# A change to a kernel

A Trainium2 kernel in Tile. Each change is traced through the code before it is run; then its result is given, and at the end why.

## The inputs

From the reference program:

~~~python
D_MODEL = 1024
BATCH = 1
SEQ = 256
DEPTH = 1
MIX_DIM = D_MODEL
HEAD_DIM = 64
ATTN_DIM = MIX_DIM // 2
N_ATTN_HEADS = ATTN_DIM // HEAD_DIM
POOL_DIM = MIX_DIM - ATTN_DIM
POOL_WINDOWS = (2, 4, 8, 16)
N_POOL_GROUPS = len(POOL_WINDOWS)
POOL_GROUP_DIM = POOL_DIM // N_POOL_GROUPS
Q_BLOCK = 128
IN_DIM = POOL_DIM + 3 * ATTN_DIM + N_ATTN_HEADS
N_EXPERT_GROUPS = 4
EXPERTS_PER_GROUP = 8
TOP_K = 2
D_EXPERT = D_MODEL // 2
PLE_DIM = 256
EPS = 1e-6
kernel_name = "hybrid_pool_fox_hmoe_ple"
_drawn_inputs = setup_inputs
def setup_inputs(seed: int = 0) -> dict:
    key = jax.random.key(seed)
    ks = jax.random.split(key, 24)
    L, D, H = DEPTH, D_MODEL, N_ATTN_HEADS
    G, E, F = N_EXPERT_GROUPS, EXPERTS_PER_GROUP, D_EXPERT
    nrm = lambda k, shape, fan_in: jax.random.normal(k, shape, jnp.float32) * (fan_in ** -0.5)
    gain = lambda k, shape: 1.0 + 0.02 * jax.random.normal(k, shape, jnp.float32)
    return {
        "x": jax.random.normal(ks[0], (BATCH, SEQ, D), jnp.float32),
        "p": jax.random.normal(ks[1], (L, BATCH, SEQ, PLE_DIM), jnp.float32),
        "g_mix": gain(ks[2], (L, D)),
        "w_in": nrm(ks[3], (L, D, IN_DIM), D),
        "b_f": jnp.linspace(1.0, 4.0, H, dtype=jnp.float32)[None, :] + 0.1 * jax.random.normal(ks[4], (L, H), jnp.float32),
        "w_pool": nrm(ks[5], (L, N_POOL_GROUPS, POOL_GROUP_DIM, POOL_GROUP_DIM), POOL_GROUP_DIM),
        "s_pool": gain(ks[6], (L, POOL_DIM)),
        "w_out": nrm(ks[7], (L, MIX_DIM, D), MIX_DIM),
        "g_ffn": gain(ks[8], (L, D)),
        "w_grp": nrm(ks[9], (L, D, G), D),
        "b_grp": 0.01 * jax.random.normal(ks[10], (L, G), jnp.float32),
        "w_rt": nrm(ks[11], (L, D, G * E), D),
        "b_rt": 0.01 * jax.random.normal(ks[12], (L, G * E), jnp.float32),
        "w_e_gate": nrm(ks[13], (L, G, E, D, F), D),
        "w_e_up": nrm(ks[14], (L, G, E, D, F), D),
        "w_e_down": nrm(ks[15], (L, G, E, F, D), F),
        "g_ple": gain(ks[16], (L, D)),
        "w_ple_gate": nrm(ks[17], (L, D, D), D),
        "w_ple_proj": nrm(ks[18], (L, PLE_DIM, D), PLE_DIM),
        "g_final": gain(ks[19], (D,)),
    }
def setup_inputs(seed=0):
    import zlib
    import numpy as np
    out = dict(_drawn_inputs(seed))
    spreads = {}
    factors = {'s_pool': 2.706,
     'b_grp': 8.0,
     'b_rt': 17.559,
     'g_ple': 64.0,
     'g_final': 8.009,
     'g_ffn': 3.869}
    for name, (base, spread) in spreads.items():
        noise = np.random.default_rng([zlib.crc32(name.encode()), seed]).standard_normal(out[name].shape)
        drawn = base * np.exp(spread * noise) if base else spread * noise
        out[name] = __import__('jax').numpy.asarray(drawn.astype(out[name].dtype))
    for name, factor in factors.items():
        out[name] = (out[name] * factor).astype(out[name].dtype)
    return out
~~~

## The kernel

This version passes the check below. Parts that the changes do not touch are left out, as marked.

~~~python
from contextlib import ExitStack
import concourse.bass as bass
import concourse.tile as tile
from concourse import mybir
from concourse.masks import make_identity
from concourse._compat import with_exitstack
F32 = mybir.dt.float32
F32R = mybir.dt.float32r
BF = mybir.dt.bfloat16
I32 = mybir.dt.int32
U32 = mybir.dt.uint32
AF = mybir.ActivationFunctionType
ALU = mybir.AluOpType
AX = mybir.AxisListType
PSUM = bass.MemoryType.PSUM
NEG = -1.0e30
EPS = 1e-6
WINDOWS = (2, 4, 8, 16)
@with_exitstack
def layer_kernel(ctx, tc, x, p, g_mix, w_in, b_f, w_pool, s_pool, w_out, g_ffn, w_grp, b_grp,
                 w_rt, b_rt, w_e_gate, w_e_up, w_e_down, g_ple, w_ple_gate, w_ple_proj, g_final, out):
    nc = tc.nc
    T, D = 256, 1024
    HD = 64
    NE, CAP = 32, 32
    const = ctx.enter_context(tc.tile_pool(name="const", bufs=1))
    big = ctx.enter_context(tc.tile_pool(name="big", bufs=1))
    wk = ctx.enter_context(tc.tile_pool(name="wk", bufs=1))
    st = ctx.enter_context(tc.tile_pool(name="st", bufs=1))
    psA = ctx.enter_context(tc.tile_pool(name="psA", bufs=2, space=PSUM))
    psB = ctx.enter_context(tc.tile_pool(name="psB", bufs=4, space=PSUM))
    def acc(name):
        return psA.tile([128, 512], F32, tag="acc", name=name)
    def tb_(name):
        return psA.tile([128, 512], F32, tag="t", name=name)
    def bankB(name):
        return psB.tile([128, 512], F32, tag="b", name=name)
    def region(i, name, dt=F32):
        return big.tile([128, 2048], dt, tag=f"R{i}", name=name)
    def halves(ids, name, rows):
        ts = [big.tile([128, 1024], F32, tag=f"R{i}", name=f"{name}{z}")
              .rearrange("p (k c) -> p k c", k=rows // 2) for z, i in enumerate(ids)]
        return ts, lambda r: ts[r // (rows // 2)][:, r % (rows // 2), :]
    def quarter(i, name, dt=F32):
        return big.tile([128, 1024], dt, tag=f"Q{i}", name=name)
    X = big.tile([128, 2, D], F32, tag="X", name="X")
    x_v = x[0].rearrange("(b p) d -> p b d", p=128)
    win_v = w_in[0].rearrange("(p k) c -> p k c", k=8)
    def by_cols(i, name, c0):
        ws = []
        for ch in range(2):
            w = region(i + ch, f"{name}{ch}").rearrange("p (k c) -> p k c", k=8)
            nc.sync.dma_start(w, win_v[:, :, c0 + 256 * ch:c0 + 256 * ch + 256])
            ws.append(w)
        return ws
    w_v = [t for kh in range(2) for t in halves((f"{8 + kh}a", f"{8 + kh}b"), f"w_v{kh}", 4)[0]]
    def load_v(k2):
        nc.sync.dma_start(w_v[k2], win_v[:, 2 * k2:2 * k2 + 2, 1536:2048])
    gm = const.tile([128, 8], F32, name="gm")
# ... lines 60 to 69 left out
    rows = const.tile([1, 44], F32, name="rows")
# ... lines 71 to 74 left out
    BD = region(7, "BD")
# ... lines 76 to 78 left out
    gf = const.tile([128, 8], F32, name="gf")
    nc.sync.dma_start(gf, g_ffn[0].rearrange("(p k) -> p k", k=8))
    gfn = const.tile([128, 2, 4], F32, name="gfn")
    nc.sync.dma_start(gfn, g_ffn[0].rearrange("(h p k) -> p h k", h=2, k=4))
    gp = const.tile([128, 4, 2], F32, name="gp")
    nc.sync.dma_start(gp, g_ple[0].rearrange("(q p k) -> p q k", q=4, k=2))
    wr = const.tile([128, 2, 4, 36], F32, name="wr")
# ... lines 86 to 94 left out
    ident = const.tile([128, 128], F32, name="ident")
    make_identity(nc, ident)
    ones = const.tile([128, 128], F32, name="ones")
    nc.gpsimd.memset(ones, 1.0)
    def rsqrt_steps(dst, sa, sb, name):
        t = st.tile([128, 3], F32, tag="rs", bufs=3, name=name)
# ... lines 101 to 119 left out
    def run(*steps):
        steps = list(steps)
        while steps:
            steps = [g for g in steps if next(g, run) is not run]
    def rsqrt(*args):
        run(rsqrt_steps(*args))
    def sumsq(dst, src, name):
        junk = wk.tile([128, src.shape[1]], BF, tag="b", bufs=2, name=name)
        return nc.scalar.activation(junk, src, AF.Square, scale=D ** -0.5, accum_out=dst)
    def split(dst, src, parts=1):
        a = src.shape[1] if len(src.shape) == 3 else 1
        hi, lo = (dst[:, z * 1024:(z + 1) * 1024].rearrange("p (a b) -> p a b", a=a) for z in range(2))
        if a == 1:
            hi, lo = hi[:, 0, :], lo[:, 0, :]
        for i in range(parts):
            n = src.shape[1] // parts
            r = slice(i * n, (i + 1) * n)
            nc.scalar.copy(hi[:, r], src[:, r])
            nc.vector.tensor_tensor(lo[:, r], src[:, r], hi[:, r].bitcast(F32), op=ALU.subtract)
        return hi, lo
# ... lines 140 to 142 left out
    POOL_ORDER = (3, 2, 1, 0)
# ... lines 144 to 150 left out
    def split_upto(n):
        while nsplit[0] < min(n, len(pieces)):
            i = nsplit[0]
            nm, src = pieces[i]
            ready[nm] = split(region(2 + i % 3, "sp_" + nm, F32R), src, 2 if i == 0 else 1)
            nsplit[0] += 1
    ident_bf = const.tile([128, 128], BF, tag="bf0", name="ident_bf")
    nc.gpsimd.tensor_copy(ident_bf, ident)
    triu = const.tile([128, 128], F32, name="triu")
    nc.gpsimd.affine_select(triu, ones, pattern=[[1, 128]], compare_op=ALU.is_ge, fill=0.0,
                            base=0, channel_multiplier=-1)
    negm = const.tile([128, 128], BF, tag="bf1", name="negm")
# ... lines 163 to 166 left out
    rsel = const.tile([128, 4], F32, name="rsel")
    for s in range(4):
        nc.vector.tensor_reduce(rsel[:, s:s + 1], id4[:, :, s, :], axis=AX.XY, op=ALU.add)
    rone = const.tile([128, 1], F32, name="rone")
    nc.vector.tensor_add(rone, rsel[:, 1:2], rsel[:, 3:4])
    hsel = const.tile([128, 2, 4], F32, name="hsel")
    hone = const.tile([128, 2], F32, name="hone")
# ... lines 174 to 178 left out
    iou = const.tile([128, 32], U32, name="iou")
    nc.gpsimd.iota(iou, pattern=[[1, 32]], base=0, channel_multiplier=0)
    slot1 = const.tile([128, 32], F32, name="slot1")
    nc.gpsimd.iota(slot1, pattern=[[1, 32]], base=1, channel_multiplier=0,
                   allow_small_or_imprecise_dtypes=True)
    grev = const.tile([128, 4], F32, name="grev")
# ... lines 185 to 187 left out
    ramp = const.tile([128, 4, 16], F32, name="ramp")
# ... lines 189 to 195 left out
    in_order = ExitStack()
    in_order.enter_context(tc.manual_schedule(engines={mybir.EngineType.PE, mybir.EngineType.DVE,
                                                       mybir.EngineType.Activation}))
    aTh = region(0, "aTh", F32R).rearrange("p (k t) -> p k t", k=8)
    aTl = region(1, "aTl", F32R).rearrange("p (k t) -> p k t", k=8)
    def x_transposes(tb, kh):
        pt = (tb_ if kh else acc)(f"at{tb}{kh}")
        for k4 in range(4):
            nc.tensor.transpose(pt[:, k4 * 128:(k4 + 1) * 128], X[:, tb, 4 * kh + k4::8], ident)
        return pt.rearrange("p (k t) -> p k t", k=4), wk.tile([128, 4, 128], F32, tag="a", bufs=3, name=f"a32{tb}{kh}")
    def x_gain(ats, tb, kh):
        pt, a32 = ats[tb, kh]
        nc.vector.tensor_tensor(a32, pt, gm[:, 4 * kh:4 * kh + 4, None].to_broadcast([128, 4, 128]), op=ALU.mult)
    def x_split(ats, tb, kh, eng=nc.vector):
        r = (slice(None), slice(4 * kh, 4 * kh + 4), slice(tb * 128, (tb + 1) * 128))
        nc.scalar.copy(aTh[r], ats[tb, kh][1])
        eng.tensor_tensor(aTl[r], ats[tb, kh][1], aTh[r].bitcast(F32), op=ALU.subtract)
    def mm3(o, l, r, first, last):
        for i, (a, b) in enumerate(((l[0], r[0]), (l[0], r[1]), (l[1], r[0]))):
            nc.tensor.matmul(o, lhsT=a, rhs=b, start=first and i == 0, stop=last and i == 2)
    ps_v = [bankB(f"ps_v{tb}") for tb in range(2)]
    def v_step(k2, tb):
        wh, wl = ready[f"v{k2}"]
        ts = slice(tb * 128, (tb + 1) * 128)
        for kk in range(2):
            k = 2 * k2 + kk
            mm3(ps_v[tb], (aTh[:, k, ts], aTl[:, k, ts]), (wh[:, kk, :], wl[:, kk, :]), k == 0, k == 7)
# ... lines 223 to 241 left out
    r1 = const.tile([128, 2], F32, name="r1")
    ss1 = st.tile([128, 2], F32, name="ss1")
# ... lines 244 to 256 left out
    V = big.tile([128, 1024], F32, tag="R5a", name="V").rearrange("p (b c) -> p b c", b=2)
    U = big.tile([128, 1024], F32, tag="R5b", name="U").rearrange("p (m t) -> p m t", m=4)
    for tb in range(2):
        nc.scalar.activation(V[:, tb, :], ps_v[tb], AF.Copy, scale=r1[:, tb:tb + 1])
    psf = tb_("ps_f")
    for k in range(8):
        for i, a in enumerate((aTh, aTl)):
            nc.tensor.matmul(psf[0:16, :T], lhsT=wfs[:, k].rearrange("p z c -> p (z c)"), rhs=a[:, k, :],
                             start=k == 0 and i == 0, stop=k == 7 and i == 1)
    psb = tb_("ps_b")
    nc.tensor.matmul(psb[:, :44], lhsT=ones[0:1, :], rhs=rows, start=True, stop=True)
    split_upto(6)
    dg = wk.tile([128, 2, 128], F32, tag="k", bufs=3, name="dg")
    for tb in range(2):
        nc.vector.tensor_scalar(dg[:, tb, :], ident, r1[:, tb:tb + 1], None, op0=ALU.mult)
    fT = wk.tile([16, T], F32, tag="k", bufs=3, name="fT")
    nc.vector.tensor_copy(fT, psf[0:16, :T])
    bB = const.tile([128, 44], F32, name="bB")
    nc.vector.tensor_copy(bB, psb[:, :44])
    QK = region(6, "QK").rearrange("p (z m t) -> p z m t", z=2, m=4)
    qT, kT = QK[:, 0], QK[:, 1]
    def feature_block(nm, m):
        ps = bankB(f"ps_{nm}{m}")
        wh, wl = ready[f"{nm}{m}"]
        for k in range(8):
            mm3(ps[:, :T], (wh[:, k, :], wl[:, k, :]), (aTh[:, k, :], aTl[:, k, :]), k == 0, k == 7)
        split_upto(nsplit[0] + 1)
        return ps
    def evacuate(ps, dst, m, scl=1.0):
        nc.vector.scalar_tensor_tensor(dst[:, m, :], ps[:, :T], scl, rB, op0=ALU.mult, op1=ALU.mult)
    cTh = [quarter(z, f"cTh{z}", F32R).rearrange("p (m t) -> p m t", m=4) for z in range(2)]
    cTl = [quarter(2, "cTl0", F32R).rearrange("p (m t) -> p m t", m=4)]
    def pool_group(g):
        u, src = U[:, g, :], U[:, g, :]
        for lv in range(g + 1):
            n = 1 << lv
            dst = BD[:, 512 + 256 * (lv % 2):768 + 256 * (lv % 2)]
            nc.gpsimd.tensor_copy(dst[:, 0:n], src[:, 0:n])
            nc.gpsimd.tensor_tensor(dst[:, n:T], src[:, n:T], src[:, 0:T - n], op=ALU.add)
            src = dst
        nc.gpsimd.tensor_tensor(src[:, 0:16], src[:, 0:16], ramp[:, g, :], op=ALU.mult)
        nc.gpsimd.tensor_scalar(src, src, 1.0 / WINDOWS[g], None, op0=ALU.mult)
        nc.gpsimd.tensor_tensor(u, src, u, op=ALU.subtract)
    def pool_map(g):
        ps = bankB(f"ps_y{g}")
        nc.tensor.matmul(ps[:, :T], lhsT=wpl[:, g, :], rhs=U[:, g, :], start=True, stop=True)
        nc.scalar.activation(cTh[0][:, g, :], ps[:, :T], AF.Copy, scale=sp[:, g:g + 1])
        nc.vector.scalar_tensor_tensor(cTl[0][:, g, :], ps[:, :T], sp[:, g:g + 1],
                                       cTh[0][:, g, :].bitcast(F32), op0=ALU.mult, op1=ALU.subtract)
    ps = [feature_block("u", POOL_ORDER[i]) for i in range(2)]
    pss = tb_("ps_s")
    nc.tensor.transpose(pss[:, 0:4], sprow, ident[0:4, 0:4])
    psr = tb_("ps_r")
    for tb in range(2):
        nc.tensor.matmul(psr[:, tb * 128:(tb + 1) * 128], lhsT=ones, rhs=dg[:, tb, :], start=True, stop=True)
    rB = wk.tile([128, T], F32, tag="k", bufs=3, name="rB")
    nc.vector.tensor_copy(rB, psr[:, :T])
    sp = const.tile([128, 4], F32, name="sp")
# ... lines 315 to 318 left out
    LF = wk.tile([128, 2, 4, 32], F32, tag="k", bufs=3, name="LF")
    nc.gpsimd.memset(LF, 0.0)
    warm = st.tile([1, 1], F32, name="warm")
    psz = tb_("ps_z")
    for tb in range(2):
        for z in range(2):
            nc.tensor.matmul(psz[:, tb * 8:tb * 8 + 8], lhsT=fT[:, tb * 128:(tb + 1) * 128],
                             rhs=ident[0:16, 8 * z:8 * z + 8], start=z == 0, stop=z == 1)
    fz = st.tile([128, 2, 8], F32, name="fz")
    for tb in range(2):
        nc.vector.scalar_tensor_tensor(fz[:, tb, :], psz[:, tb * 8:tb * 8 + 8], r1[:, tb:tb + 1],
                                       bB[:, 0:8], op0=ALU.mult, op1=ALU.add)
    fe = st.tile([128, 2, 8], F32, name="fe")
    nc.vector.scalar_tensor_tensor(fe, fz, -1.0, fz, op0=ALU.mult, op1=ALU.min)
    fm = st.tile([128, 2, 8], F32, name="fm")
# ... lines 334 to 349 left out
    evacuate(ps, qT, 0, HD ** -0.5)
    psc = tb_("ps_c")
    LFm = LF.rearrange("p b r j -> p b (r j)")
    nc.tensor.matmul(psc[:, 0:128], lhsT=LFm[:, 0, :], rhs=triu, start=True, stop=True)
    nc.tensor.matmul(psc[:, 128:256], lhsT=LFm[:, 0, :], rhs=ones, start=True, stop=False)
    nc.tensor.matmul(psc[:, 128:256], lhsT=LFm[:, 1, :], rhs=triu, start=False, stop=True)
    chi = wk.tile([128, T], F32R, tag="k", bufs=3, name="chi")
# ... lines 357 to 360 left out
    def bias_rows(name, tag, hi, lo, one):
        c = wk.tile([128, T], F32R, tag=tag, name=name)
        nc.vector.tensor_scalar(cpart, clo, lo, one, op0=ALU.mult, op1=ALU.add)
        nc.vector.scalar_tensor_tensor(c, chi, hi, cpart, op0=ALU.mult, op1=ALU.add)
        return c
# ... lines 366 to 373 left out
    def scores(hp):
        S = [acc(f"S{2 * hp + s}") for s in range(2)]
        for c0, n, q0 in ((0, 128, 0), (128, 256, 128)):
# ... lines 377 to 389 left out
        for s in range(2):
            nmx = st.tile([128, 2], F32, tag="nmx", bufs=4, name=f"nmx{2 * hp + s}")
# ... lines 392 to 394 left out
        for s in range(2):
            Pm = wk.tile([128, 384], F32, tag="a", bufs=3, name=f"P{2 * hp + s}")
            rsum = st.tile([128, 2], F32, tag="rsum", bufs=4, name=f"rsum{2 * hp + s}")
# ... lines 398 to 403 left out
        for s in range(2):
            Pm = Ps[s]
            rinv = st.tile([128, 2], F32, tag="rinv", bufs=4, name=f"rinv{2 * hp + s}")
# ... lines 407 to 410 left out
    def p_transposes(hp, Ps):
        pts = []
        for s in range(2):
            pt = tb_(f"pt{2 * hp + s}")
            for b in range(3):
                nc.tensor.transpose(pt[:, b * 128:(b + 1) * 128], Ps[s][:, b * 128:(b + 1) * 128], ident)
            PT = wk.tile([128, 384], F32, tag="b", bufs=2, name=f"PT{2 * hp + s}")
            nc.scalar.copy(PT, pt[:, :384])
            pts.append(PT)
        return pts
    def values(hp, pts):
        if hp == 0:
            cTl.append(big.tile([128, 1024], F32R, tag="R5b", name="cTl1").rearrange("p (m t) -> p m t", m=4))
        po = tb_(f"pv{hp}")
        for c0, ps_, first, last in ((0, (0, 0), True, True), (128, (0, 1), True, False),
                                     (128, (1, 2), False, True)):
# ... lines 427 to 434 left out
    def out_proj(m, tbs=(0, 1), dhs=(0, 1)):
        if not po:
            po.extend(bankB(f"po{i}") for i in range(4))
        wh, wl = ready[f"o{m}"]
        for tb in tbs:
            ts = slice(tb * 128, (tb + 1) * 128)
            l = (cTh[m // 4][:, m % 4, ts], cTl[m // 4][:, m % 4, ts])
            for dh in dhs:
                ds = slice(dh * 512, (dh + 1) * 512)
                mm3(po[2 * tb + dh], l, (wh[:, ds], wl[:, ds]), m == 0, m == 7)
        if m < 5:
            split_upto(nsplit[0] + 1)
# ... lines 447 to 453 left out
    PT_ = p_transposes(0, Ps)
    for hp in range(1, 4):
# ... lines 456 to 458 left out
        PT_ = p_transposes(hp, Ps)
# ... lines 460 to 466 left out
    ones_bf = const.tile([128, 128], BF, tag="bf0", name="ones_bf")
    nc.gpsimd.tensor_copy(ones_bf, ones)
    triu_bf = const.tile([128, 128], BF, tag="bf1", name="triu_bf")
    nc.gpsimd.tensor_copy(triu_bf, triu)
    ss2 = st.tile([128, 2, 2], F32, name="ss2")
    r2 = const.tile([128, 2], F32, name="r2")
    L = st.tile([128, 2, 36], F32, name="L")
    gmx = st.tile([128, 2], F32, name="gmx")
    goh = st.tile([128, 2, 4], F32, name="goh")
    gfi = st.tile([128, 2], F32, name="gfi")
    ML = st.tile([128, 2, 32], F32, name="ML")
    tv = st.tile([128, 2, 8], F32, name="tv")
    ti = st.tile([128, 2, 8], U32, name="ti")
    oh = st.tile([128, 2, 2, 32], BF, name="oh")
    sel = st.tile([128, 2, 32], F32, name="sel")
    pm = ML
    oq0 = wk.tile([128, 2, 128], F32, tag="c0", name="oq0")
    orr0 = wk.tile([128, 2, 128], F32, tag="c1", name="or0")
    selr = st.tile([128, 4], F32, name="selr")
    tTs, psls, pcss, g0 = {}, {}, {}, {}
    def chunk(tb, dh, k):
        return X[:, tb, dh * 512 + k:(dh + 1) * 512:4]
    def add_mixed(tb, dh, eng=nc.vector):
        xs = X[:, tb, dh * 512:(dh + 1) * 512]
        eng.tensor_tensor(xs, xs, po[2 * tb + dh], op=ALU.add)
    def square_half(tb, dh):
        sumsq(ss2[:, tb, dh:dh + 1], X[:, tb, dh * 512:(dh + 1) * 512], f"sq2{tb}{dh}")
    def half_transposes(tb, dh):
        pt = tb_(f"tt{tb}{dh}")
        for k in range(4):
            nc.tensor.transpose(pt[:, k * 128:(k + 1) * 128], chunk(tb, dh, k), ident)
        if dh == 0:
            tTs[tb] = quarter(0, f"tT{tb}").rearrange("p (h k t) -> p h k t", h=2, k=4)
        nc.scalar.copy(tTs[tb][:, dh], pt.rearrange("p (k t) -> p k t", k=4))
    def half_logits(tb, dh):
        if dh == 0:
            psls[tb] = acc(f"ps_l{tb}")
        for k in range(4):
            nc.tensor.matmul(psls[tb][:, 0:36], lhsT=tTs[tb][:, dh, k, :], rhs=wr[:, dh, k, :],
                             start=dh == 0 and k == 0, stop=dh == 1 and k == 3)
    def norm2(tb):
        return rsqrt_steps(r2[:, tb:tb + 1], ss2[:, tb, 0:1], ss2[:, tb, 1:2], f"r2{tb}")
    def choose_group(tb):
        t1 = slice(tb, tb + 1)
        nc.vector.scalar_tensor_tensor(L[:, tb, :], psls[tb][:, 0:36], r2[:, t1], bB[:, 8:44],
                                       op0=ALU.mult, op1=ALU.add)
        nc.vector.tensor_reduce(gmx[:, t1], L[:, tb, 0:4], axis=AX.X, op=ALU.max)
        nc.vector.scalar_tensor_tensor(goh[:, tb, :], L[:, tb, 0:4], gmx[:, t1], grev,
                                       op0=ALU.is_equal, op1=ALU.mult)
        nc.vector.tensor_reduce(gfi[:, t1], goh[:, tb, :], axis=AX.X, op=ALU.max)
        nc.vector.scalar_tensor_tensor(ML[:, tb, :].rearrange("p (g e) -> p g e", g=4),
                                       goh[:, tb, :, None].to_broadcast([128, 4, 8]), gfi[:, t1],
                                       L[:, tb, 4:36].rearrange("p (g e) -> p g e", g=4),
                                       op0=ALU.subtract, op1=ALU.add)
    def choose_experts(tb):
        nc.vector.max(tv[:, tb, :], ML[:, tb, :])
        nc.vector.max_index(ti[:, tb, :], tv[:, tb, :], ML[:, tb, :])
        nc.vector.tensor_tensor(oh[:, tb], ti[:, tb, 0:2, None].to_broadcast([128, 2, 32]),
                                iou[:, None, :].to_broadcast([128, 2, 32]), op=ALU.is_equal)
    def slots(dst, tb, e0, n):
        nc.vector.tensor_tensor(dst.rearrange("p (e s) -> p e s", e=n),
                                pm[:, tb, e0:e0 + n, None].to_broadcast([128, n, 32]),
                                slot1[:, None, :].to_broadcast([128, n, 32]), op=ALU.is_equal)
    def count(tb):
        pcs = pcss[tb] = acc(f"ps_cs{tb}")
        parts = [(triu_bf, tb)] + ([(ones_bf, 0)] if tb else [])
        for n, (l, b) in enumerate(parts):
            for j in range(2):
                nc.tensor.matmul(pcs[:, 0:32], lhsT=l, rhs=oh[:, b, j, :], start=n == 0 and j == 0,
                                 stop=n == len(parts) - 1 and j == 1)
    def first_slots(tb):
        e4 = lambda t: t.rearrange("p (e s) -> p e s", e=4)
        nc.vector.tensor_add(sel[:, tb, :], oh[:, tb, 0, :], oh[:, tb, 1, :])
        yield
        nc.vector.tensor_scalar(selr, sel[:, tb, 0:4], r2[:, tb:tb + 1], None, op0=ALU.mult)
        yield
        nc.vector.tensor_tensor(e4(oq0[:, tb, :]), pcss[tb][:, 0:4, None].to_broadcast([128, 4, 32]),
                                slot1[:, None, :].to_broadcast([128, 4, 32]), op=ALU.is_equal)
        yield
        nc.vector.tensor_tensor(e4(orr0[:, tb, :]), e4(oq0[:, tb, :]),
                                selr[:, :, None].to_broadcast([128, 4, 32]), op=ALU.mult)
    def all_slots(tb):
        nc.vector.tensor_tensor(pm[:, tb, :], pcss[tb][:, 0:32], sel[:, tb, :], op=ALU.mult)
        slots(oq0[:, tb, :], tb, 0, 4)
    def first_gather(tb, ks):
        for k in ks:
            if k not in g0:
                g0[k] = tb_(f"g0{k}") if k in (4, 5) else bankB(f"g0{k}")
            nc.tensor.matmul(g0[k][:, 0:128], lhsT=X[:, tb, k::8], rhs=orr0[:, tb, :],
                             start=tb == 0, stop=tb == 1)
    def first_gain(ks):
        for k in ks:
            if k % 2:
                nc.scalar.activation(xgs[0][:, k, :], g0[k][:, 0:128], AF.Copy, scale=gf[:, k:k + 1])
            else:
                nc.vector.tensor_scalar(xgs[0][:, k, :], g0[k][:, 0:128], gf[:, k:k + 1], None, op0=ALU.mult)
    def out_half(tb, dh, ms):
        for m in ms:
            out_proj(m, (tb,), (dh,))
# ... lines 566 to 591 left out
    run(norm2(1), first_slots(0))
    first_gather(0, range(6))
    choose_group(1)
    choose_experts(1)
    count(1)
    run(first_slots(1))
    first_gather(1, range(4))
    xgs, sws = {}, {}
    xgs[0] = quarter(0, "xg0").rearrange("p (k s) -> p k s", k=8)
    first_gain(range(4))
    for tb in range(2):
        all_slots(tb)
    ngm = st.tile([128, 2], F32, name="ngm")
    nc.gpsimd.tensor_scalar(ngm, gmx, -1.0, None, op0=ALU.mult)
    gex = st.tile([128, 2, 4], F32, name="gex")
    gsum = st.tile([128, 2], F32, name="gsum")
    for tb in range(2):
        nc.scalar.activation(gex[:, tb, :], L[:, tb, 0:4], AF.Exp, bias=ngm[:, tb:tb + 1],
                             accum_out=gsum[:, tb:tb + 1])
    dv = st.tile([128, 2], F32, name="dv")
    nc.gpsimd.tensor_tensor(dv, tv[:, :, 1], tv[:, :, 0], op=ALU.subtract)
    nc.scalar.activation(dv, dv, AF.Exp)
    nc.scalar.activation(warm, dv[0:1, 0:1], AF.Silu)
    comb = st.tile([128, 2, 32], F32, name="comb")
    combf = st.tile([128, 2, 32], F32, name="combf")
    ovi = st.tile([1, 1], I32, name="ovi")
    def combine_weights():
        gw = st.tile([128, 2], F32, name="gw")
        nc.vector.reciprocal(gw, gsum)
        w1 = st.tile([128, 2], F32, name="w1")
        nc.vector.tensor_scalar(w1, dv, 1.0, None, op0=ALU.add)
        nc.vector.reciprocal(w1, w1)
        nc.vector.tensor_mul(w1, w1, gw)
        w2 = st.tile([128, 2], F32, name="w2")
        nc.vector.tensor_mul(w2, w1, dv)
        nc.vector.tensor_tensor(comb, oh[:, :, 0, :], w1[:, :, None].to_broadcast([128, 2, 32]), op=ALU.mult)
        nc.vector.tensor_tensor(combf, oh[:, :, 1, :], w2[:, :, None].to_broadcast([128, 2, 32]), op=ALU.mult)
        nc.vector.tensor_add(comb, comb, combf)
    def check_capacity():
        pct = acc("ps_ct")
        for n in range(4):
            nc.tensor.matmul(pct[:, 0:32], lhsT=ones_bf, rhs=oh[:, n // 2, n % 2, :], start=n == 0, stop=n == 3)
        cmx = st.tile([128, 1], F32, name="cmx")
        nc.vector.tensor_reduce(cmx, pct[:, 0:32], axis=AX.X, op=ALU.max)
        fit = st.tile([128, 1], F32, name="fit")
        nc.vector.tensor_scalar(fit, cmx, float(CAP), None, op0=ALU.is_le)
        nc.vector.tensor_scalar(ovi, cmx[0:1, :], float(CAP), None, op0=ALU.is_gt)
        nc.vector.tensor_scalar(combf, comb, fit, None, op0=ALU.mult)
    wg_v = w_e_gate[0].rearrange("g e (p k) f -> (g e) p k f", k=8)
    wu_v = w_e_up[0].rearrange("g e (p k) f -> (g e) p k f", k=8)
    wd_v = w_e_down[0].rearrange("g e (c p) d -> (g e) p c d", p=128)
    queue = [("8a", "8b"), ("9a", "9b"), 10, 11, 12, 13, 14, 15, 0, 1, 7, 16, 17, 6, 18, 19, 2, 3, 4, ("5a", "5b")]
    def stream(name, src):
        i = queue.pop(0)
        rows = src.shape[1]
        if isinstance(i, tuple):
            ts, row = halves(i, name, rows)
            for z, t in enumerate(ts):
                nc.sync.dma_start(t, src[:, z * rows // 2:(z + 1) * rows // 2, :])
            return i, row
        w = region(i, name).rearrange("p (k c) -> p k c", k=rows)
        nc.sync.dma_start(w, src)
        return i, lambda r: w[:, r, :]
    def whole_region():
        return queue.pop(next(n for n, i in enumerate(queue) if not isinstance(i, tuple)))
    first = [None, None]
    def load_first(z):
        t = quarter(3 - z, f"w_first{z}").rearrange("p (k f) -> p k f", k=2)
        nc.sync.dma_start(t, wg_v[0, :, 2 * z:2 * z + 2, :])
        first[z] = t
    def load_last():
# ... lines 663 to 673 left out
        return gu, dn
    def load_pair(pi):
        if pi == NE // 2 - 1:
            return load_last()
        es = (2 * pi, 2 * pi + 1)
        gu, dn, used = {}, {}, []
        for kh in range(2):
            for nm, v in (("g", wg_v), ("u", wu_v)):
                for j, e in enumerate(es):
                    if (nm, e, kh) == ("g", 0, 0):
                        load_first(0)
                        gu[nm, j, kh] = lambda r: first[r // 2][:, r % 2, :]
                        continue
                    i, gu[nm, j, kh] = stream(f"w{nm}{e}{kh}", v[e, :, 4 * kh:4 * kh + 4, :])
                    used.append(i)
                    if (nm, e, kh) == ("u", 3, 0):
                        load_first(1)
        for ch in range(2):
            for j, e in enumerate(es):
                i, dn[j, ch] = stream(f"wd{e}{ch}", wd_v[e, :, 2 * ch:2 * ch + 2, :])
                used.append(i)
        if pi == 0:
            used[0:2] = [("8a", "9a"), ("8b", "9b")]
        queue.extend(used)
        return gu, dn
    def one_hots(q):
        oq = wk.tile([128, 2, 128], F32, tag="c0", name=f"oq{q}")
        orr = wk.tile([128, 2, 128], F32, tag="c1", name=f"or{q}")
        for tb in range(2):
            slots(oq[:, tb, :], tb, 4 * q, 4)
            nc.vector.tensor_scalar(orr[:, tb, :], oq[:, tb, :], r2[:, tb:tb + 1], None, op0=ALU.mult)
        return oq, orr
    def gather(q, kh, orr):
        if q not in xgs:
            t = quarter((0, 2)[q % 2], f"xg{q}") if q <= ZQ + 1 else late_rows[:, (q % 2) * 1024:(q % 2 + 1) * 1024]
            xgs[q] = t.rearrange("p (k s) -> p k s", k=8)
        xg = xgs[q]
        pg = tb_(f"pgx{q}{kh}")
        for k4 in range(4):
            for tb in range(2):
                nc.tensor.matmul(pg[:, k4 * 128:(k4 + 1) * 128], lhsT=X[:, tb, 4 * kh + k4::8],
                                 rhs=orr[:, tb, :], start=tb == 0, stop=tb == 1)
        nc.vector.tensor_tensor(xg[:, 4 * kh:4 * kh + 4, :], pg.rearrange("p (k t) -> p k t", k=4),
                                gf[:, 4 * kh:4 * kh + 4, None].to_broadcast([128, 4, 128]), op=ALU.mult)
    def scatter_weights(q, oq):
        oc = wk.tile([128, 2, 128], F32, tag="c2", name=f"oc{q}")
        for tb in range(2):
            nc.vector.tensor_tensor(oc[:, tb, :].rearrange("p (e s) -> p e s", e=4),
                                    oq[:, tb, :].rearrange("p (e s) -> p e s", e=4),
                                    combf[:, tb, 4 * q:4 * q + 4, None].to_broadcast([128, 4, 32]), op=ALU.mult)
        pw = tb_(f"sw{q}p")
        for tb in range(2):
            nc.tensor.transpose(pw[:, tb * 128:(tb + 1) * 128], oc[:, tb, :], ident)
        sw = wk.tile([128, 2, 128], F32, tag="k", bufs=3, name=f"sw{q}")
        nc.scalar.copy(sw, pw[:, :256].rearrange("p (b t) -> p b t", b=2))
        sws[q] = sw
    pair_w = load_pair(0)
    def gate_up(pi, kh, gu, pg):
        xg = xgs[pi // 2]
        for k in range(4 * kh, 4 * kh + 4):
            for c in range(4):
                j = c % 2
                sl = 64 * (pi % 2) + 32 * j
                nc.tensor.matmul(pg[32 * c:32 * c + 32, :], lhsT=xg[:, k, sl:sl + 32],
                                 rhs=gu["gu"[c // 2], j, kh](k % 4), start=k == 0, stop=k == 7,
                                 tile_position=(0, 32 * c))
    def hidden(pi, pg):
        act = wk.tile([128, 512], F32, tag="a", bufs=3, name=f"act{pi}")
        nc.scalar.activation(act[64:128, :], pg[0:64, :], AF.Silu)
        nc.vector.tensor_mul(act[64:128, :], act[64:128, :], pg[64:128, :])
        return act
    def hidden_transposes(pi, act):
        pa = tb_(f"pa{pi}")
        for c in range(4):
            nc.tensor.transpose(pa[:, c * 64:(c + 1) * 64], act[64:128, c * 128:(c + 1) * 128],
                                ident[64:128, 64:128])
        at = wk.tile([128, 4, 64], F32, tag="b", bufs=2, name=f"at{pi}")
        nc.vector.tensor_copy(at, pa[:, :256].rearrange("p (c s) -> p c s", c=4))
        return at
    def down(pi, act, dn):
        at = hidden_transposes(pi, act)
        pd = acc(f"pd{pi}")
        for c in range(4):
            for gI in range(4):
                j, dh = gI % 2, gI // 2
                nc.tensor.matmul(pd[32 * gI:32 * gI + 32, :], lhsT=at[:, c, 32 * j:32 * j + 32],
                                 rhs=dn[j, c // 2](c % 2)[:, dh * 512:(dh + 1) * 512],
                                 start=c == 0, stop=c == 3, tile_position=(0, 32 * gI))
        return pd
    def stack(pi, pd, ys):
        rs = slice(64 * (pi % 2), 64 * (pi % 2) + 64)
        nc.scalar.copy(ys[rs, 0:512], pd[0:64, :])
        nc.vector.tensor_copy(ys[rs, 512:1024], pd[64:128, :])
    def add_to_x(tb, dh, ps):
        xs = X[:, tb, dh * 512:(dh + 1) * 512]
        nc.vector.tensor_add(xs, xs, ps)
    Y = [bankB(f"Y{i}") for i in range(4)]
    ZQ = 4
    def scatter(q, ys):
        for i in range(4):
            nc.tensor.matmul(Y[i], lhsT=sws[q][:, i // 2, :], rhs=ys[:, (i % 2) * 512:(i % 2 + 1) * 512],
                             start=q == 0, stop=q == ZQ)
    def load_embedding():
        p_in = wk.tile([128, 2, 256], F32, tag="b", bufs=2, name="p_in")
        nc.sync.dma_start(p_in, p[0, 0].rearrange("(b p) e -> p b e", p=128))
        i, wpp = stream("wpp", w_ple_proj[0].rearrange("(k p) c -> p k c", p=128))
        queue.append(i)
        return p_in, wpp
    def embedding(p_in, wpp):
        psp = tb_("ps_p")
        for k in range(2):
            for tb in range(2):
                nc.tensor.transpose(psp[:, k * 256 + tb * 128:k * 256 + (tb + 1) * 128],
                                    p_in[:, tb, k * 128:(k + 1) * 128], ident)
        pT = wk.tile([128, 2, T], F32, tag="a", bufs=3, name="pT")
        nc.vector.tensor_copy(pT, psp.rearrange("p (k t) -> p k t", k=2))
        for i in range(4):
            ps = tb_(f"pp{i}")
            for k in range(2):
                nc.tensor.matmul(ps, lhsT=pT[:, k, (i // 2) * 128:(i // 2 + 1) * 128],
                                 rhs=wpp(k)[:, (i % 2) * 512:(i % 2 + 1) * 512], start=k == 0, stop=k == 1)
            nc.scalar.copy(PP[:, i // 2, (i % 2) * 512:(i % 2 + 1) * 512], ps)
    def load_gate():
        v = w_ple_gate[0].rearrange("(q p k) c -> q p k c", q=4, k=2)
        return [stream(f"wpg{i}", v[i])[1] for i in range(4)]
    ys = None
    for pi in range(2 * ZQ + 2):
        q, pr = pi // 2, pi % 2
        gu, dn = pair_w
        if pi == 2:
            PP = region(whole_region(), "PP").rearrange("p (b d) -> p b d", b=2)
            emb = load_embedding()
        if pi == 2 * ZQ + 1:
            wpg = load_gate()
            r_ht = whole_region()
            late_rows = region(whole_region(), "late_rows")
        pair_w = load_pair(pi + 1)
        pg = acc(f"pg{pi}")
        gate_up(pi, 0, gu, pg)
        if pi == 0:
            first_gather(1, (4, 5))
            for k in (6, 7):
                for tb in range(2):
                    first_gather(tb, (k,))
            combine_weights()
            first_gain(range(4, 8))
            check_capacity()
        elif pr == 0:
            scatter(q - 1, ys)
        if pr == 0:
            ys = quarter(1, f"ys{q}")
        gate_up(pi, 1, gu, pg)
        act = hidden(pi, pg)
        if pi == 0:
            scatter_weights(0, oq0)
        nqs = (q + 1,) if pr == 0 else ((6, 7) if q == ZQ else ())
        if nqs:
            oq, orr = one_hots(nqs[0])
            gather(nqs[0], 0, orr)
        if pi == 3:
            embedding(*emb)
        pd = down(pi, act, dn)
        stack(pi, pd, ys)
        for n, nq in enumerate(nqs):
            if n:
                oq, orr = one_hots(nq)
                gather(nq, 0, orr)
            gather(nq, 1, orr)
            scatter_weights(nq, oq)
        if pi == 0:
            in_order.close()
    scatter(ZQ, ys)
    for i in range(4):
        add_to_x(i // 2, i % 2, Y[i])
    def dense_path():
        tD = region(r_ht, "tD").rearrange("p (k t) -> p k t", k=8)
        for tb in range(2):
            for kh in range(2):
                pt = tb_(f"td{tb}{kh}")
                for k4 in range(4):
                    nc.tensor.transpose(pt[:, k4 * 128:(k4 + 1) * 128], X[:, tb, 4 * kh + k4::8], ident)
                nc.vector.tensor_copy(tD[:, 4 * kh:4 * kh + 4, tb * 128:(tb + 1) * 128],
                                      pt.rearrange("p (k t) -> p k t", k=4))
        dgd = wk.tile([128, 2, 128], F32, tag="c0", name="dgd")
        prd = tb_("prd")
        for tb in range(2):
            nc.vector.tensor_scalar(dgd[:, tb, :], ident, r2[:, tb:tb + 1], None, op0=ALU.mult)
            nc.tensor.matmul(prd[:, tb * 128:(tb + 1) * 128], lhsT=ones, rhs=dgd[:, tb, :], start=True, stop=True)
        rbd = wk.tile([128, T], F32, tag="c1", name="rbd")
# ... lines 863 to 867 left out
        with tc.For_i(0, NE, 1) as e:
            aD = [wk.tile([128, 2, T], F32, tag="b", bufs=2, name=f"aD{z}") for z in range(2)]
            for c in range(4):
                ph = [acc(f"ph{c}{j}") for j in range(2)]
                for j in range(2):
                    wgu = quarter(j, f"wgu{c}{j}").rearrange("p (k f) -> p k f", k=8)
                    nc.gpsimd.dma_start(wgu, wgu_v[j][bass.ds(e, 1), :, :, c * 128:(c + 1) * 128]
                                      .rearrange("o p k f -> p (o k) f"))
# ... lines 876 to 881 left out
            cc = st.tile([128, 2], F32, tag="cc", name="cc")
            nc.vector.tensor_copy(cc, comb[:, :, bass.ds(e, 1)].rearrange("p b o -> p (b o)"))
            for dh in range(2):
                pdd = [tb_(f"pdd{dh}{tb}") for tb in range(2)]
                for c in range(4):
                    wdc = wk.tile([128, 512], F32, tag="a", bufs=3, name=f"wdc{dh}{c}")
# ... lines 888 to 899 left out
    def chunk2(m):
        q, k = m // 2, m % 2
        return slice(256 * q + k, 256 * (q + 1), 2)
    hT = region(r_ht, "hT").rearrange("p (m t) -> p m t", m=8)
    for tb in range(2):
        for mh in range(2):
            pt = tb_(f"ht{tb}{mh}")
            for m4 in range(4):
                nc.tensor.transpose(pt[:, m4 * 128:(m4 + 1) * 128], X[:, tb, chunk2(4 * mh + m4)], ident)
# ... lines 909 to 911 left out
    Z = [bankB(f"Z{i}") for i in range(4)]
    NP, NQ = NE // 2, NE // 4
    def logits(g, tb):
        return Z[g][:, 256 * tb:256 * tb + 256]
    def z_part(g):
        for m in range(8):
            for tb in range(2):
                nc.tensor.matmul(logits(g, tb), lhsT=hT[:, m, tb * 128:(tb + 1) * 128],
                                 rhs=wpg[m // 2](m % 2)[:, 256 * g:256 * g + 256],
                                 start=m == 0 and tb == 0, stop=False)
    yTs, zls, ysl, zsl = {}, {}, {}, {}
    def half_of(pi):
        return slice(64 * (pi % 2), 64 * (pi % 2) + 64)
    def gained(pi):
        yTs[pi] = wk.tile([128, 8, 64], F32, tag="a", bufs=3, name=f"yT{pi}")
        pt = tb_(f"yt{pi}")
        rs = half_of(pi)
        for m in range(8):
            nc.tensor.transpose(pt[:, m * 64:(m + 1) * 64], ysl[pi // 2][rs, chunk2(m)], ident[rs, rs])
        nc.vector.tensor_tensor(yTs[pi], pt.rearrange("p (m s) -> p m s", m=8),
                                gpm[:, :, None].to_broadcast([128, 8, 64]), op=ALU.mult)
    def rows_out(pi, pd):
        q = pi // 2
        if pi % 2 == 0:
            ysl[q] = quarter(1, f"ys{q}")
            zsl[q] = quarter(3, f"zs{q}")
        stack(pi, pd, ysl[q])
        gained(pi)
    def z_rows(pi, ms=range(8)):
        if ms[0] == 0:
            zls[pi] = acc(f"zl{pi}")
        for m in ms:
            for dh in range(2):
                nc.tensor.matmul(zls[pi][64 * dh:64 * dh + 64, :], lhsT=yTs[pi][:, m, :],
                                 rhs=wpg[m // 2](m % 2)[:, dh * 512:(dh + 1) * 512],
                                 start=m == 0, stop=m == 7, tile_position=(0, 64 * dh))
        if ms[-1] == 7:
            stack(pi, zls[pi], zsl[pi // 2])
    def y_scatter(q, dh):
        pys = [tb_(f"y{q}{tb}{dh}") for tb in range(2)]
        for tb in range(2):
            nc.tensor.matmul(pys[tb], lhsT=sws[q][:, tb, :], rhs=ysl[q][:, dh * 512:(dh + 1) * 512],
                             start=True, stop=True)
        for tb in range(2):
            add_to_x(tb, dh, pys[tb])
    def z_scatter(q, n=128, gs=range(4)):
        for g in gs:
            for tb in range(2):
                nc.tensor.matmul(logits(g, tb), lhsT=sws[q][0:n, tb, :], rhs=zsl[q][0:n, 256 * g:256 * g + 256],
                                 start=False, stop=False)
    def y_scatters(q):
        for dh in range(2):
            y_scatter(q, dh)
    gfB, last = None, None
    def last_gain():
        nonlocal gfB, last
        gfr = quarter(0, "gfr")
        nc.gpsimd.dma_start(gfr[0:1, :], g_final.rearrange("(o d) -> o d", o=1))
        last = region(r_ht, "last")
        gfB = last[:, 0:D]
        for dh in range(2):
            ps = tb_(f"gfb{dh}")
            nc.tensor.matmul(ps, lhsT=ones[0:1, :], rhs=gfr[0:1, dh * 512:(dh + 1) * 512], start=True, stop=True)
            nc.scalar.copy(gfB[:, dh * 512:(dh + 1) * 512], ps)
    swq = sw1 = w = None
    def last_slots():
        nonlocal swq, sw1, w
        w = st.tile([128, 2], F32, name="w")
        nc.vector.tensor_reduce(w[:, 0:1], sws[NQ - 1], axis=AX.XY, op=ALU.add)
        swq = wk.tile([128, 2, 128], F32R, tag="k", bufs=3, name="swq")
        nc.vector.tensor_scalar(swq, sws[NQ - 1], 0.0, None, op0=ALU.is_gt)
        oq1 = wk.tile([128, 2, 128], F32, tag="c0", name="oq1")
        ps = tb_("sw1p")
        for tb in range(2):
            nc.vector.tensor_tensor(oq1[:, tb, :].rearrange("p (g s) -> p g s", g=4),
# ... lines 987 to 989 left out
        for tb in range(2):
            nc.tensor.matmul(ps[:, 256:257], lhsT=oq1[:, tb, :], rhs=combf[:, tb, NE - 1:NE],
                             start=tb == 0, stop=tb == 1)
        sw1 = wk.tile([128, 2, 128], F32R, tag="c1", name="sw1")
# ... lines 994 to 1002 left out
    def fill(pi, n):
        for f in todo[pi][n]:
            f()
    for pi in range(2 * ZQ + 2, NP - 1):
        gu, dn = pair_w
        pair_w = load_pair(pi + 1)
        pg = acc(f"pg{pi}")
        gate_up(pi, 0, gu, pg)
        fill(pi, 0)
        gate_up(pi, 1, gu, pg)
        act = hidden(pi, pg)
        fill(pi, 1)
        pd = down(pi, act, dn)
        rows_out(pi, pd)
        fill(pi, 2)
    ctx.enter_context(tc.manual_schedule(engines={mybir.EngineType.PE, mybir.EngineType.DVE,
                                                  mybir.EngineType.Activation}))
    pi, Q = NP - 1, NQ - 1
    gu, dn = pair_w
    ss3 = st.tile([128, 2, 2], F32, name="ss3")
    r3 = const.tile([128, 2], F32, name="r3")
    pgs, acts, ats1, zl1 = {}, {}, {}, {}
    wide, zhl = (big.tile([128, 512], dt, tag=f"R{i}", name=nm)
# ... lines 1026 to 1029 left out
    def rows_of(j):
        return slice(half_of(pi).start + 32 * j, half_of(pi).start + 32 * j + 32)
    def gate_up1(j, kh):
        if kh == 0:
            pgs[j] = acc(f"pg{pi}{j}")
        for k in range(4 * kh, 4 * kh + 4):
            for c in range(4):
                nc.tensor.matmul(pgs[j][32 * c:32 * c + 32, 0:256], lhsT=xgs[Q][:, k, rows_of(j)],
                                 rhs=gu["gu"[c // 2], j, kh](k % 4)[:, 256 * (c % 2):256 * (c % 2) + 256],
                                 start=k == 0, stop=k == 7, tile_position=(0, 32 * c))
    def hidden1(j):
        a = acts[j] = wk.tile([128, 256], F32, tag="a", bufs=3, name=f"act{pi}{j}")
        nc.scalar.activation(a[64:128, :], pgs[j][0:64, 0:256], AF.Silu)
        nc.vector.tensor_mul(a[64:128, :], a[64:128, :], pgs[j][64:128, 0:256])
    def hidden_transposes1(j):
        pa = tb_(f"pa{pi}{j}")
        for c in range(2):
            nc.tensor.transpose(pa[:, c * 64:(c + 1) * 64], acts[j][64:128, c * 128:(c + 1) * 128],
                                ident[64:128, 64:128])
        ats1[j] = wk.tile([128, 2, 64], F32, tag="b", bufs=2, name=f"at{pi}{j}")
        nc.vector.tensor_copy(ats1[j], pa[:, 0:128].rearrange("p (c s) -> p c s", c=2))
    def down1(j, dh, rhs):
        pd = acc(f"pd{pi}{j}{dh}")
        for c in range(4):
            for g in range(4):
                nc.tensor.matmul(pd[32 * g:32 * g + 32, 0:128],
                                 lhsT=ats1[j][:, c % 2, 32 * (c // 2):32 * (c // 2) + 32],
                                 rhs=rhs(c)[:, chunk2(g)], start=c == 0, stop=c == 3, tile_position=(0, 32 * g))
        nc.scalar.activation(wide[:, j, dh, :], pd[:, 0:128], AF.Copy, scale=w[:, 1:2] if j else 1.0)
    def pair_of(d, src):
        hi, lo = d
        nc.scalar.copy(hi, src)
        nc.vector.tensor_tensor(lo, src, hi.bitcast(F32), op=ALU.subtract)
    def last_rows(dh):
        for g in range(4):
            pair_of([yhl[rows_of(1), n, 4 * dh + g, :] for n in range(2)], wide[32 * g:32 * g + 32, 1, dh, :])
    def y_last(dh):
        pys = [(acc if dh and not tb else tb_)(f"yl{tb}{dh}") for tb in range(2)]
        for tb in range(2):
            for n in range(2):
                nc.tensor.matmul(pys[tb], lhsT=swq[:, tb, :], rhs=yhl[:, n, 4 * dh:4 * dh + 4, :],
                                 start=n == 0, stop=n == 1)
        return pys
    def add_last(dh, pys):
        for tb in range(2):
            xs = X[:, tb, dh * 512:(dh + 1) * 512].rearrange("p (q c k) -> p q k c", q=2, k=2)
            nc.vector.tensor_add(xs, xs, pys[tb].rearrange("p (q k c) -> p q k c", q=2, k=2))
    def gained1(j, dh):
        if pi not in yTs:
            yTs[pi] = wk.tile([128, 8, 64], F32, tag="a", bufs=3, name=f"yT{pi}")
        pt = tb_(f"yt{pi}{j}{dh}")
        nc.tensor.transpose(pt[:, 0:128], wide[:, j, dh, :], ident)
        nc.vector.tensor_tensor(yTs[pi][:, 4 * dh:4 * dh + 4, 32 * j:32 * j + 32],
                                pt[:, 0:128].rearrange("p (m s) -> p m s", m=4),
                                gpm[:, 4 * dh:4 * dh + 4, None].to_broadcast([128, 4, 32]), op=ALU.mult)
    def z_rows1(j, ms):
        if ms[0] == 0:
            zl1[j] = acc(f"zl{pi}{j}")
        for m in ms:
            for g in range(4):
                nc.tensor.matmul(zl1[j][32 * g:32 * g + 32, 0:256], lhsT=yTs[pi][:, m, 32 * j:32 * j + 32],
                                 rhs=wpg[m // 2](m % 2)[:, 256 * g:256 * g + 256],
                                 start=m == 0, stop=m == 7, tile_position=(0, 32 * g))
    def square3(tb, dh):
        sumsq(ss3[:, tb, dh:dh + 1], X[:, tb, dh * 512:(dh + 1) * 512], f"sq3{tb}{dh}")
# ... lines 1095 to 1129 left out
    gained1(1, 1)
    ys0 = y_last(0)
    last_rows(1)
    add_last(0, ys0)
    for tb in range(2):
        square3(tb, 0)
# ... lines 1136 to 1147 left out
        for tb in range(2):
# ... lines 1149 to 1153 left out
    r4 = const.tile([128, 2], F32, name="r4")
    ss4 = st.tile([128, 2, 2], F32, name="ss4")
    out_v = out[0].rearrange("(b p) d -> p b d", p=128)
    sgs = [wk.tile([128, 512], F32, tag="a", bufs=3, name=f"sg{i}") for i in range(3)] + [last[:, 1024:1536]]
    sl = [(i // 2, slice((i % 2) * 512, (i % 2 + 1) * 512)) for i in range(4)]
    def gate(i):
        tb, ds = sl[i]
        for c in range(2):
            nc.scalar.activation(sgs[i][:, 256 * c:256 * c + 256], logits(2 * (i % 2) + c, tb), AF.Sigmoid,
                                 scale=r3[:, tb:tb + 1])
    def weigh(i):
        tb, ds = sl[i]
        nc.vector.tensor_mul(sgs[i], sgs[i], PP[:, tb, ds])
    def add(i, eng=nc.vector):
        tb, ds = sl[i]
        eng.tensor_tensor(X[:, tb, ds], X[:, tb, ds], sgs[i], op=ALU.add)
    def square(i):
        tb, ds = sl[i]
        sumsq(ss4[:, tb, i % 2:i % 2 + 1], X[:, tb, ds], f"sq4{i}")
    def gain(i, eng=nc.vector):
        tb, ds = sl[i]
        eng.tensor_tensor(sgs[i], X[:, tb, ds], gfB[:, ds], op=ALU.mult)
    def store(i, eng):
        tb, ds = sl[i]
        if eng is nc.vector:
            nc.vector.tensor_scalar(sgs[i], sgs[i], r4[:, tb:tb + 1], None, op0=ALU.mult)
        else:
            nc.scalar.activation(sgs[i], sgs[i], AF.Copy, scale=r4[:, tb:tb + 1])
        (nc.sync if i % 2 else nc.scalar).dma_start(out_v[:, tb, ds], sgs[i])
    def norm4(tb):
        return rsqrt_steps(r4[:, tb:tb + 1], ss4[:, tb, 0:1], ss4[:, tb, 1:2], f"r4{tb}")
# ... lines 1185 to 1210 left out
_INS = ['x', 'p', 'g_mix', 'w_in', 'b_f', 'w_pool', 's_pool', 'w_out', 'g_ffn', 'w_grp', 'b_grp',
        'w_rt', 'b_rt', 'w_e_gate', 'w_e_up', 'w_e_down', 'g_ple', 'w_ple_gate', 'w_ple_proj', 'g_final']
_OUTS = [((1, 256, 1024), 'float32')]
def kernel(**inputs):
# ... lines 1215 to 1221 left out
    for name in _INS:
        a = _np.ascontiguousarray(inputs[name])
        arrays[f"in_{name}_dram"] = a
        args.append(nc.dram_tensor(f"in_{name}_dram", a.shape, _mybir.dt.from_np(a.dtype), kind="ExternalInput").ap())
    for i, (shape, dtype) in enumerate(_OUTS):
        dt = _mybir.dt.from_np(_np.dtype(dtype))
        args.append(nc.dram_tensor(f"out_{i}_dram", shape, dt, kind="ExternalOutput").ap())
# ... lines 1229 to 1233 left out
~~~

## The check

Each version is built for the chip and then run in the instruction-level simulator with its race detector on. The run must end, and the outputs must be finite and agree with the reference within bounds. A version can fail by a data race, a semaphore race, a deadlock, NaN or inf, wrong values, a read of memory that it has not written, or a refusal by the build. The simulator fills memory that was never written with NaN and refuses most reads of bytes that still belong to an earlier tile. Tile gives a tile its slot at its first write; tiles of one tag take their slots in the order in which the code first writes them, while other ready work may be reordered; a deadlock over slots is found when the kernel is built.

## Change 1, to the kernel above

~~~diff
--- before.py
+++ after.py
@@ -628,7 +628,7 @@
         nc.vector.tensor_tensor(combf, oh[:, :, 1, :], w2[:, :, None].to_broadcast([128, 2, 32]), op=ALU.mult)
         nc.vector.tensor_add(comb, comb, combf)
     def check_capacity():
-        pct = acc("ps_ct")
+        pct = tb_("ps_ct")
         for n in range(4):
             nc.tensor.matmul(pct[:, 0:32], lhsT=ones_bf, rhs=oh[:, n // 2, n % 2, :], start=n == 0, stop=n == 3)
         cmx = st.tile([128, 1], F32, name="cmx")
@@ -796,8 +796,34 @@
     def load_gate():
         v = w_ple_gate[0].rearrange("(q p k) c -> q p k c", q=4, k=2)
         return [stream(f"wpg{i}", v[i])[1] for i in range(4)]
-    ys = None
-    for pi in range(2 * ZQ + 2):
+    pws = [pair_w, load_pair(1)]
+    pgs0 = [acc(f"pg{pi}") for pi in range(2)]
+    gate_up(0, 0, pws[0][0], pgs0[0])
+    first_gather(1, (4, 5))
+    for k in (6, 7):
+        for tb in range(2):
+            first_gather(tb, (k,))
+    first_gain(range(4, 8))
+    gate_up(1, 0, pws[1][0], pgs0[1])
+    gate_up(0, 1, pws[0][0], pgs0[0])
+    act0 = hidden(0, pgs0[0])
+    combine_weights()
+    check_capacity()
+    gate_up(1, 1, pws[1][0], pgs0[1])
+    pair_w = load_pair(2)
+    ys = quarter(1, "ys0")
+    pd = down(0, act0, pws[0][1])
+    act1 = hidden(1, pgs0[1])
+    stack(0, pd, ys)
+    pd = down(1, act1, pws[1][1])
+    scatter_weights(0, oq0)
+    oq, orr = one_hots(1)
+    stack(1, pd, ys)
+    for kh in range(2):
+        gather(1, kh, orr)
+    scatter_weights(1, oq)
+    in_order.close()
+    for pi in range(2, 2 * ZQ + 2):
         q, pr = pi // 2, pi % 2
         gu, dn = pair_w
         if pi == 2:
@@ -810,22 +836,11 @@
         pair_w = load_pair(pi + 1)
         pg = acc(f"pg{pi}")
         gate_up(pi, 0, gu, pg)
-        if pi == 0:
-            first_gather(1, (4, 5))
-            for k in (6, 7):
-                for tb in range(2):
-                    first_gather(tb, (k,))
-            combine_weights()
-            first_gain(range(4, 8))
-            check_capacity()
-        elif pr == 0:
+        if pr == 0:
             scatter(q - 1, ys)
-        if pr == 0:
             ys = quarter(1, f"ys{q}")
         gate_up(pi, 1, gu, pg)
         act = hidden(pi, pg)
-        if pi == 0:
-            scatter_weights(0, oq0)
         nqs = (q + 1,) if pr == 0 else ((6, 7) if q == ZQ else ())
         if nqs:
             oq, orr = one_hots(nqs[0])
@@ -840,8 +855,6 @@
                 gather(nq, 0, orr)
             gather(nq, 1, orr)
             scatter_weights(nq, oq)
-        if pi == 0:
-            in_order.close()
     scatter(ZQ, ys)
     for i in range(4):
         add_to_x(i // 2, i % 2, Y[i])
~~~

### Trace

1. The hunks, in order.
- Hunk 1: `pct` moves from tag "acc" to tag "t". Both are in `psA`, 2 slots each, one bank per slot.
- Hunk 2: pairs 0 and 1 are peeled out of the loop. `load_pair(1)` and `load_pair(2)` precede all work on pair 1. `pg0` and `pg1` are live together on "acc". `first_gain(4..7)` moves before `combine_weights`. `scatter_weights(0)`, `one_hots(1)` and `gather(1)` move after `down(1)`. `in_order.close()` moves to the end of pair 1. Touches "acc", "t", "b" (psB), wk "a", "b", "c0", "c1", "c2", "k", Q0 to Q3, `queue`.
- Hunks 3 and 4: the `pi == 0` branches leave the loop, which now starts at 2.

2. The region queue. `load_pair` was called for 0, then for pi+1 on each trip: 0, 1, 2, then at pi == 2 `whole_region()` and `load_embedding()`, then 3. The new code calls 0, 1, 2, then the same pi == 2 block. The pops and the order of DMAs on the sync queue are unchanged.
- Pair 0 streams 11 tiles (g0 kh0 goes to `first`): g1h0→8a/8b, u0h0→9a/9b, u1h0→10, g0h1→11, g1h1→12, u0h1→13, u1h1→14, wd→15, 0, 1, 7. It appends (8a,9a), (8b,9b), 10 … 7.
- Pair 1 (experts 2, 3): g2h0→16, g3h0→17, u2h0→6, u3h0→18, then `load_first(1)` into Q2, g2h1→19, g3h1→2, u2h1→3, u3h1→4, wd→5a/5b, (8a,9a), (8b,9b), 10.
- Pair 2: kh0→11, 12, 13, 14; kh1→15, 0, 1, 7; wd→16, 17, 6, 18.

3. Does any weight DMA wait for a matmul that stands behind one needing a later DMA? The new PE order is gu(0,0), gathers, gu(1,0), gu(0,1), `pct`, gu(1,1), down0, down1.
- gu(0,0) needs `first[1]` for k = 2, 3. `load_first(1)` is traced inside `load_pair(1)`, before the call, so `first[1]` is set. It sits behind the loads into 16, 17, 6, 18, whose earlier users are attention-phase tiles or nothing printed.
- gu(1,0) needs 16, 17, 6, 18, all issued ahead of `first[1]`, which gu(0,0) already waited for as its own tile; each has its own dependency from Tile.
- Pair 1's wd into 8a/9a/8b/9b/10 waits for the readers of pair 0's kh0 tiles, which are gu(0,0) only. They are first needed by down1.
- Pair 2's kh0 waits for gu(0,1); kh1 waits for down0; wd waits for gu(1,0). Every pair 1 load is ahead of them on the queue.
- Each wait points to an earlier PE instruction with earlier loads, so no cycle forms.

4. `load_pair(2)` is traced before `down(0)`, which still reads R15, R0, R1, R7. Do the new tiles overwrite them? They are new tiles on `bufs=1` tags, so the DMA gets the slot only after the release of the old tile, which depends on all its accessors, down0 included. down0 needs no load behind that DMA. The overwrite is ordered.

5. Tag "acc", two slots. First writes: `ps_cs0`, `ps_l1`, `ps_cs1`, pg0, pg1, pd0, pd1, pg2.
- pg0 needs `ps_cs0` free, pg1 needs `ps_cs1` free. Their last readers are `all_slots(tb)`, traced before hunk 2 on DVE.
- pd0 needs pg0, released by `hidden(0)`: Silu on ACT, `tensor_mul` on DVE, both after gu(0,1) and before down0.
- pd1 needs pg1, released by `hidden(1)`, traced before `down(1)`; it depends on gu(1,1), earlier on PE.
- pg2 needs pd0, released by `stack(0)`.
- With both slots held by pg0 and pg1, an "acc" `pct` would be a third; hunk 1 removes that demand.

6. Tag "t", two slots. `g04` and `g05` take both in `first_gather(0, range(6))`. They are finished by `first_gather(1, (4, 5))` and read by `first_gain(range(4, 8))`: k = 4 on DVE, k = 5 on ACT. Both are traced before `check_capacity`, so `ps_ct` finds g04's slot. Its reader `tensor_reduce(cmx, pct...)` follows on DVE. Then pa0, pa1, sw0p, pgx10, pgx11, sw1p alternate, each read straight after its writes. None is held across two later allocations.

7. PSUM written-bits. The Trainium skill, PSUM — Partial Sum Buffer, states that a first matmul clears the bits of its own bank only, on the quadrants written. pg0 and pg1 are separate tiles in separate banks, so interleaving gu(0,·) and gu(1,·) leaves each group intact: `start=k == 0` in kh 0, `stop=k == 7` in kh 1. `pct` begins with `start=n == 0`, which covers stale bits from g04. g06 and g07 take psB slots of g00 and g01, freed by `first_gain(range(4))`.

8. Moved reads and their writers.
- gu(1,0) reads `xgs[0][:, 0:4, 64:128]` (`sl` = 64, 96), written full width by `first_gain(range(4))`. gu(0,1) and gu(1,1) read k = 4..7, written by `first_gain(range(4, 8))`, which is traced earlier.
- `first_gain` uses `gf` and g0 only, nothing from `combine_weights`.
- `combine_weights` precedes `check_capacity`, which writes `combf` from `comb` and `fit`; both `scatter_weights` calls come later.
- `ys`: `stack(0)` writes rows 0:64, `stack(1)` rows 64:128, both column halves. At pi = 2, `scatter(0, ys)` reads it with `sws[0]` and `start=q == 0`, before `ys` is rebound to `ys1`.
- `xgs[1]` is filled for kh 0 and 1 before gu(2,0). It goes to Q2, whose tile `w_first1` is read only by gu(0,0).
- `pair_w` holds pair 2 on loop entry. Old trip pi = 1 had `nqs` empty and no embedding, so nothing is lost.

9. SBUF work tags.
- c0: `oq1` needs `oq0` released; its last reader `scatter_weights(0, oq0)` is traced just before `one_hots(1)`. c1: `or1` follows `orr0`, last read by the gathers.
- c2: `oc1` follows `oc0`, read by the sw0p transposes, ahead of gather(1) on PE.
- "a" (3 slots): act0, act1. "b" (2 slots): at0, at1, then `p_in`, which waits for down0.
- "k" (3 slots): sw0, sw1, same sequence as before.
- Q1: `ys0` is first written at `stack(0)`, as before. No tag or size is added.

10. The in-order window now covers pair 1. Is any instruction placed ahead of its own producer across PE, DVE and ACT? All three follow trace order, and steps 5, 6 and 9 show every slot release traced before the write that needs it. ACT: first_gain, Silu0, Silu1, stack0, sw0, stack1, sw1. DVE: `at0` copy, `hidden(1)` mul, stack0, `at1` copy, oc0, one_hots, stack1. PE in down1 waits on the `at1` copy, which waits on pa1 and act1, both earlier. The removed branches held no explicit waits, and `in_order.close()` is still called once. The earlier users of some regions lie in left-out lines, and the load order into them is unchanged.

11. No fault was found in slots, ordering, bits or values. The riskiest new access is the first write of `ps_ct` while both "acc" slots are held and "t" was held by g04 and g05; `first_gain(range(4, 8))`, traced before `check_capacity()`, closes it. The residual risk is a slot deadlock at build under the longer in-order window. The forecast is a pass.

Verdict before the run: it passes the check (chance of passing: 86 in 100).

### Result

The version passed the check. It also gave the right result on a Trainium2 chip.

## Why change 1 passed

A near version deadlocked:

~~~text
DeadlockException: Deadlock detected!
Tile oq1_1559 (needed by I-1561, InstTensorTensor from kernel.py::527) is waiting for a slot of tag 'c0' of pool 'wk' (bufs=1); all of that tag's slots are held by oq0_1143.
Tile wu61_1628 (needed by I-1629, InstDMACopy from kernel.py::653) is waiting for a slot of tag 'R11' of pool 'big' (bufs=1); all of that tag's slots are held by wg40_1481.
Tile wu71_1630 (needed by I-1631, InstDMACopy from kernel.py::653) is waiting for a slot of tag 'R12' of pool 'big' (bufs=1); all of that tag's slots are held by wg50_1483.
[cut]
~~~

From that version to this one:

~~~diff
--- before.py
+++ after.py
@@ -817,6 +817,6 @@
     stack(0, pd, ys)
     pd = down(1, act1, pws[1][1])
+    scatter_weights(0, oq0)
     oq, orr = one_hots(1)
-    scatter_weights(0, oq0)
     stack(1, pd, ys)
     for kh in range(2):
~~~

The tightest place is tag "c0" of pool `wk`, which has one slot (the message: `bufs=1`). `oq0` holds it until its last reader, the `oc` multiply in `scatter_weights(0, oq0)`. `one_hots(1)` writes `oq1` into the same tag through `slots(...)`. Both instructions run on DVE, before `in_order.close()`. The passing version traces `scatter_weights(0, oq0)` ahead of `oq, orr = one_hots(1)`, so the slot is released before it is wanted.

The near version swaps those two lines. Its message names the pair: `oq1_1559`, needed by I-1561, waits for the slot held by `oq0_1143`. The release needs the `oc` multiply, now traced behind I-1561 on the same engine. That `manual_schedule` stops DVE from running it early is likely.

The R11 and R12 lines likely follow from this. `wg40` and `wg50` are read by `gate_up(2, 0)`, which needs `xg1` from `gather(1, ...)`, which needs `or1`, made from `oq1`. So `wu61` and `wu71` never get those regions.

The rule comes from the code and the message: in an in-order window, the last reader of a one-slot tag stands before the next tile's first write on that engine. A deadlock found at build gives no program for a chip.

The trace in hindsight. Step 9 decided it: the last reader of `oq0` is traced just before `one_hots(1)`. The message confirms step 2's `wg40`→R11 and `wg50`→R12.

Step 1 is false in saying that `load_pair(2)` precedes all work on pair 1: `pair_w = load_pair(2)` is traced after both `gate_up(1, ...)` calls, and only `load_pair(1)` comes before them.

Step 5 is false in "With both slots held by pg0 and pg1, an "acc" `pct` would be a third": `hidden(0, pgs0[0])`, the last reader of pg0, is traced before `check_capacity()`, so only pg1 is still open there (an "acc" `pct` is not run). Step 11 repeats it in "while both "acc" slots are held" and ranks `ps_ct` riskiest, while the near run fails at "c0".

Steps 3 and 10 rested on left-out lines for the regions' earlier users. The result settles the doubt about a slot deadlock at build.

To carry over. When loop trips are peeled or reordered inside a `manual_schedule` window, list each `bufs=1` tag and, where both run on one engine that the window orders, check that the old tile's last reader is traced before the new tile's first write.
